# Transformer block with state-space and differential attention mixers and expert-routed feed-forward

A Trainium2 kernel in raw Bass, and a series of changes to it. Each change is traced through the code, then its result is given.

The kernel keeps its SBUF data in one arena and orders five engine programs with hand-written semaphores. The sync queue streams weight chunks into slots, the tensor engine multiplies them, and outside the loop over experts the scalar engine drains PSUM banks 0 to 3 (`p_ready`, `p_free`), and the vector engine drains banks 4 to 7 (`x_ready`, `x_free`). The Pool queue loads other operands, computes powers and stores results. The feed-forward part loops over 16 experts with six weight slots: gate and up products land in banks 0 to 3, a Silu into `sg` and a multiply into `hT` follow, and the down products in banks 4 and 5 are copied into `yT_p` and `yT_s`. In that loop `gu_ready`, `sg_ready`, `h_done0`, `h_done1`, `d_ready0`, `d_ready1`, `d_free0` and `d_free1` hand the banks, `sg` and `hT` from one engine to the next.

## The inputs

The reference program's inputs, by name, type and shape:

~~~text
x_prompt: float32 [1, 128, 1024]
x_sample: float32 [1, 256, 1024]
cache_k: float32 [1, 1, 128, 8, 128]
cache_v: float32 [1, 1, 128, 8, 128]
state_ssd: float32 [1, 1, 2, 32, 64, 128]
c: float32 [1, 1024]
c_ctx: float32 [1024]
w_ada: float32 [1, 1024, 6144]
b_ada: float32 [1, 6144]
g_pre_mix: float32 [1, 1024]
g_post_mix: float32 [1, 1024]
g_pre_ffn: float32 [1, 1024]
g_post_ffn: float32 [1, 1024]
w_in: float32 [1, 1024, 10304]
lam_q1: float32 [1, 64]
lam_k1: float32 [1, 64]
lam_q2: float32 [1, 64]
lam_k2: float32 [1, 64]
w_subln: float32 [1, 128]
conv_w: float32 [1, 3, 3072]
conv_b: float32 [1, 3072]
dt_bias: float32 [1, 2, 32]
a_log: float32 [1, 2, 32]
d_skip: float32 [1, 32]
w_ssd_norm: float32 [1, 2048]
w_o_attn: float32 [1, 1024, 1024]
w_o_ssd: float32 [1, 2048, 1024]
w_out: float32 [1, 1024, 1024]
w_router: float32 [1, 1024, 16]
w_gate: float32 [1, 16, 1024, 2048]
w_up: float32 [1, 16, 1024, 2048]
w_down: float32 [1, 16, 2048, 1024]
~~~

## The kernel

This version passes the check below. Parts that the changes do not touch are left out, as marked.

~~~python
import math
from contextlib import ExitStack
import numpy as np
import concourse.bass as bass
from concourse import mybir
F32 = mybir.dt.float32
U32 = mybir.dt.uint32
ALU = mybir.AluOpType
ACT = mybir.ActivationFunctionType
AX = mybir.AxisListType
P = 128
NT = 3
NTOK = NT * P
D = 1024
KT = D // P
EPS = 1e-6
CW = 512
A_HEADS, A_HD, A_VD = 8, 64, 128
S_INNER, S_HEADS, S_HD, S_GROUPS, S_STATE = 2048, 32, 64, 4, 128
S_HPG = S_HEADS // S_GROUPS
NE, CAP_P, CAP_S, D_FF = 16, 16, 32, 2048
CAP = CAP_P + CAP_S
LAM_INIT = 0.8 - 0.6 * math.exp(-0.3 * 0)
# ... lines 24 to 26 left out
PAD = NTOK + 1
TOK = (0, P + 1, 2 * P + 1)
FF_SLOTS = 6
C_ID, C_TF, C_TB, C_PM, C_ON, C_COS, C_SIN, C_IO, C_END = 0, 128, 256, 384, 512, 640, 896, 1152, 1154
# ... lines 31 to 54 left out
    def __init__(self, eng, sem):
        self.eng, self.sem, self.n = eng, sem, 0
    def do(self, ins):
        self.n += 1
        return ins.then_inc(self.sem, 1)
    def settle(self):
        self.eng.wait_ge(self.sem, self.n)
def build(nc, t_in, t_out, consts, scratch):
    ctx = ExitStack()
    with ctx:
        arena = ctx.enter_context(nc.sbuf_tensor("arena", [P, 53184], F32))
        psum = ctx.enter_context(nc.psum_tensor("psum", [P, 8, 512], F32))
        sems = {}
        def sem(name):
            if name not in sems:
                sems[name] = ctx.enter_context(nc.semaphore(name))
            return sems[name]
        def at(kib, *shape):
            n = int(np.prod(shape))
            off = int(kib * 256)
            assert off + n <= 53184, (kib, shape)
            v = arena[:, off:off + n]
            if len(shape) == 1:
                return v
            names = "abcd"[:len(shape)]
            return v.rearrange(f"p ({' '.join(names)}) -> p {' '.join(names)}",
                               **{k: s for k, s in zip(names[1:], shape[1:])})
        slots = [at(16 * s, KT, CW) for s in range(FF_SLOTS)]
        cst = at(96, C_END)
        ident, tri_f, tri_b = cst[:, C_ID:C_ID + P], cst[:, C_TF:C_TF + P], cst[:, C_TB:C_TB + P]
        perm, ones = cst[:, C_PM:C_PM + P], cst[:, C_ON:C_ON + P]
        cos_t, sin_t = cst[:, C_COS:C_COS + 2 * P], cst[:, C_SIN:C_SIN + 2 * P]
        iota = cst[:, C_IO:C_IO + 2]
        sm = [101.0]
        def small(*shape):
            v = at(sm[0], *shape)
            sm[0] += int(np.prod(shape)) / 256
            assert sm[0] <= 110
            return v
        vec_a = small(96)
        vec_b = small(113)
        cond = small(KT, 2)
        mod = small(48, 2)
        aff1 = small(2 * KT, 2)
        aff2 = small(2 * KT, 2)
        gpost = small(2 * KT, 2)
        dt_w = at(203.5, KT, 64)
        dt_bias, a_neg = small(64), small(64)
        d_skip = small(S_HEADS)
        dt, cs, e_cs, dec_dt = small(NT, 64), small(NT, 64), small(NT, 64), small(NT, 64)
        e_tot, t_tot, tmp_a = small(NT, 64), small(NT, 64), small(NT, 64)
        lam_in, lam_t = small(4, A_HD), small(8)
        stat = small(48)
        neg_max, row_max, row_sum, inv_sum = small(2, 2), small(2, 2), small(2, 2), small(2, 2)
        route = small(4)
        h1T = at(110, KT, NTOK)
        mergedT = at(122, KT, NTOK)
        x0 = at(32, NT, D)
        rows_a, rows_b = at(44, P), at(44.5, P)
        junk0, junk1 = at(46, D), at(50, D)
        raw2 = at(32, 2, PAD + 2)
        conv2 = at(35.25, 2, PAD)
        th = at(38.5, 512)
        xs = at(40.5, 4, PAD)
        xTM = at(46.75, NT, 512)
        zs2 = at(52.75, 2, NT, 512)
        h0raw = at(64.75, 2, 4, P)
        h0T = at(68.75, 2, 512)
        hT1 = at(72.75, 2, 512)
        xdec = at(76.75, 2, 512)
        y1 = at(80.75, 2, 512)
        ytmp = at(84.75, 512)
        junk = at(86.75, 512)
        cbm = at(88.75, 2, 2, P)
        st_out = at(90.75, 2, 512)
        BC = at(134, 8, PAD)
        BTM = at(146.25, NT, 512)
        oT = at(152.25, 16, NTOK)
        csT = at(152.25, 2, NT, P)
        ebuf = at(176.25, 4, S_HPG, P)
        gsT = at(192.25, KT, NTOK)
        qT = at(134, A_HEADS, NTOK)
        kT = at(146, A_HEADS, 512)
        vT = at(162, 4, D)
        oTa = at(178, A_HEADS, NTOK)
        gaT = at(190, KT, NTOK)
        k_out = at(202, D)
# ... lines 142 to 173 left out
        def cols(w, c, k=0):
            return w[k * D:(k + 1) * D, c:c + CW].rearrange("(k p) n -> p k n", p=P)
        chunks = []
        def add(w, c, k=0):
            chunks.append(cols(w, c, k))
# ... lines 179 to 198 left out
        NM = len(chunks)
        assert NM % 2 == 0
        AT = {}
        units = [(g, t) for g in range(S_GROUPS) for t in range(NT)]
        def beside(g, t):
            if g + 1 < S_GROUPS:
                return [[("x", g + 1, 0), ("x", g + 1, 1)], [("x", g + 1, 2), ("x", g + 1, 3)],
                        [("z", g + 1, 0), ("z", g + 1, 1), ("z", g + 1, 2)]][t]
            return [[("g", i) for i in range(3)], [("g", i) for i in range(3, 6)], [("g", 6), ("g", 7)]][t]
        block = ctx.enter_context(nc.Block())
        @block.tensor
        def _(pe):
            n_p, n_x, n_w, n_t = [0], [0], [0], [0]
            AT["chunk_end"] = []
            def p_written():
                pe.wait_ge(sem("p_free"), n_p[0])
            def x_written():
                pe.wait_ge(sem("x_free"), n_x[0])
            def p_bank(k=1):
                n = n_p[0]
                n_p[0] += k
                if n + k > 4:
                    pe.wait_ge(sem("p_free"), n + k - 4)
                return psum[:, n % 4] if k == 1 else None
            def p_done(mm):
                mm.then_inc(sem("p_ready"), 1)
            def x_bank():
                n = n_x[0]
                n_x[0] += 1
                if n >= 4:
                    pe.wait_ge(sem("x_free"), n - 3)
                return psum[:, 4 + n % 4]
            def x_done(mm):
                mm.then_inc(sem("x_ready"), 1)
            def chunk():
                n = n_w[0]
                n_w[0] += 1
                pe.wait_ge(sem(f"w_in_slot{n % 2}"), 16 * (n // 2 + 1))
                return slots[n % 2]
            def chunk_used():
                AT["chunk_end"].append(("p_ready", n_p[0]))
            def cm_tile(w, ct, src=None, last=False):
                src = h1T if src is None else src
                b = p_bank()
                for k in range(KT):
                    mm = pe.matmul(b[:, 0:NTOK], w[:, k, ct * P:(ct + 1) * P], src[:, k, :],
                                   start=k == 0, stop=k == KT - 1)
                p_done(mm)
                if last:
                    chunk_used()
            def tm_tile(w, t, src=None, last=False):
                src = h1T if src is None else src
                b = p_bank()
                for k in range(KT):
                    mm = pe.matmul(b[:, :], src[:, k, t * P:(t + 1) * P], w[:, k, :],
                                   start=k == 0, stop=k == KT - 1)
                p_done(mm)
                if last:
                    chunk_used()
            def ada():
                w = chunk()
                b = p_bank()
                for ct in range(4):
                    for k in range(KT):
                        mm = pe.matmul(b[:, 2 * ct:2 * ct + 2], w[:, k, ct * P:(ct + 1) * P], cond[:, k, :],
                                       start=k == 0, stop=k == KT - 1)
                p_done(mm)
                chunk_used()
            def transposes(pairs):
                b = x_bank()
                at_ = 0
                for src in pairs:
                    rows, width = src.shape[0], int(np.prod(src.shape[1:]))
                    mm = pe.transpose(b[0:width, at_:at_ + rows], src, ident[0:rows, 0:rows])
                    at_ += rows
                x_done(mm)
# ... lines 275 to 348 left out
            def back_to_cm(u):
                pe.wait_ge(sem("yn_ready"), u + 1)
                transposes([y1[:, u % 2, c * P:(c + 1) * P] for c in range(4)])
# ... lines 352 to 427 left out
            def rope(i):
                pe.wait_ge(sem("p_free"), AT["q"] + i + 1)
                b = x_bank()
                x_done(pe.matmul(b[:, 0:2 * P], perm, rope_raw[:, i % 2, :], start=True, stop=True))
# ... lines 432 to 457 left out
            NA = len(pairs)
# ... lines 459 to 465 left out
            def key_blocks(t):
                return [(0, 0)] if t == 0 else [(b_, b_ + 1) for b_ in range(3)]
# ... lines 468 to 526 left out
                                   start=k == 0, stop=k == KT - 1)
            x_done(mm)
            pe.wait_ge(sem("affin_ready"), 1)
            transposes([affin[:, t, :] for t in range(NT)])
            for i, n in ((0, NE * CAP_P), (1, NE * CAP_S)):
                pe.wait_ge(sem("idx_ready"), i + 1)
                b = x_bank()
                x_done(pe.matmul(b[:, 0:n], ones[0:NE, :], idx_blk[0:NE, 0:n], start=True, stop=True))
            x_written()
            for k in range(KT):
                b = x_bank()
                x_done(pe.matmul(b[:, 0:NE * CAP_P], xn[:, 0, k * P:(k + 1) * P], S_p, start=True, stop=True))
                b = x_bank()
                pe.matmul(b[:, :], xn[:, 1, k * P:(k + 1) * P], S_s[:, 0, :], start=True, stop=False)
                x_done(pe.matmul(b[:, :], xn[:, 2, k * P:(k + 1) * P], S_s[:, 1, :], start=False, stop=True))
            pe.wait_ge(sem("SG_ready"), NT)
            for j in range(4):
                transposes([SG_s[:, t, j * P:(j + 1) * P] for t in range(2)])
            transposes([SG_p[:, j * P:(j + 1) * P] for j in range(2)])
            AT["ffn_x"] = n_x[0]
            pe.wait_ge(sem("x_free"), n_x[0])
            pe.wait_ge(sem("p_free"), n_p[0])
            with pe.Fori(0, NE) as e:
                pe.wait_ge(sem("xe_ready"), e + 1)
                for c in range(12):
                    s = (c + 2) % FF_SLOTS
                    pe.wait_ge(sem(f"ff_slot{s}"), e * 32 + 16 * (c // 6 + 1))
                    w = slots[s]
                    if c < 8:
                        j, up = c // 2, c % 2
                        bank = psum[:, 2 * up + j % 2]
                        if not up:
                            pe.wait_ge(sem(f"h_done{j % 2}"), e * 2 + j // 2)
                        for ct in range(4):
                            for k in range(KT):
                                mm = pe.matmul(bank[:, ct * CAP:(ct + 1) * CAP], w[:, k, ct * P:(ct + 1) * P],
                                               xe[:, k, :], start=k == 0, stop=k == KT - 1)
                        mm.then_inc(sem("gu_ready" if up else "ff_used"), 1)
                    else:
                        j, k2 = (c - 8) // 2, c % 2
                        bank = psum[:, 4 + j]
                        if c == 8:
                            pe.wait_ge(sem("h_done0"), e * 2 + 2)
                            pe.wait_ge(sem("h_done1"), e * 2 + 2)
                        if not k2:
                            pe.wait_ge(sem(f"d_free{j}"), e)
                        for ct in range(4):
                            for k in range(KT):
                                mm = pe.matmul(bank[:, ct * CAP:(ct + 1) * CAP], w[:, k, ct * P:(ct + 1) * P],
                                               hT[:, k2 * KT + k, :], start=k2 == 0 and ct == 0 and k == 0,
                                               stop=k2 == 1 and k == KT - 1, skip_group_check=True)
                        mm.then_inc(sem(f"d_ready{j}" if k2 else "ff_used"), 1)
            pe.wait_ge(sem("d_free0"), NE)
            pe.wait_ge(sem("d_free1"), NE)
            for j in range(6):
                for kk in range(2):
                    sl = yT_s[:, :, 4 * j:4 * j + 4] if j < 4 else yT_p[:, :, 8 * (j - 4):8 * (j - 4) + 8]
                    transposes([sl[:, 4 * kk + q].rearrange("p e c -> p (e c)") for q in range(4)])
            x_written()
            spread()
            for t in range(NT):
                for half in range(2):
                    b = p_bank()
                    js = (4, 5) if t == 0 else (0, 1, 2, 3)
                    for j in js:
                        lt = Gt[:, 4, (j - 4) * P:(j - 3) * P] if t == 0 else Gt[:, j, (t - 1) * P:t * P]
                        mm = pe.matmul(b[:, :], lt, ye[:, j, half * 512:(half + 1) * 512],
                                       start=j == js[0], stop=j == js[-1])
                    p_done(mm)
        @block.sync
        def _(sp):
            sp.dma_start(cst, consts).then_inc(sem("const_in"), 16)
            for n, src in enumerate(chunks):
                if n >= 2:
                    name, value = AT["chunk_end"][n - 2]
                    sp.wait_ge(sem(name), value)
                sp.dma_start(slots[n % 2], src).then_inc(sem(f"w_in_slot{n % 2}"), 16)
            wg, wu, wd = t_in["w_gate"][0], t_in["w_up"][0], t_in["w_down"][0]
            def expert_chunk(e, c):
                w, c0, k0 = ((wg, wu)[c % 2], c // 2, 0) if c < 8 else (wd, (c - 8) // 2, c % 2)
                return w[e, k0 * D:(k0 + 1) * D, c0 * CW:(c0 + 1) * CW].rearrange("(k p) n -> p k n", p=P)
            def load(e, c):
                s = (c + 2) % FF_SLOTS
                sp.dma_start(slots[s], expert_chunk(e, c)).then_inc(sem(f"ff_slot{s}"), 16)
            def wait_used(e, c):
                if c >= 8 and c % 2:
                    sp.wait_ge(sem(f"d_ready{(c - 8) // 2}"), e + 1)
                elif c % 2:
                    sp.wait_ge(sem("gu_ready"), e * 4 + (c // 2 + 1))
                else:
                    sp.wait_ge(sem("ff_used"), e * 6 + (c // 2 + 1))
# ... lines 618 to 633 left out
        def _(pool):
            def rows(dst, at_, src, n, s):
                pool.dma_start(dst[at_:at_ + n, :], src.rearrange("(a p) -> a p", p=P)).then_inc(sem(s), 16)
# ... lines 637 to 652 left out
            pool.dma_start(dt_w, w_in[:, DT0:DT0 + 64].rearrange("(k p) n -> p k n", p=P)).then_inc(sem("dtw_in"), 16)
            pool.memset(stat[:, 40:41], -0.5).then_inc(sem("pool_const"), 1)
            pool.wait_ge(sem("pool_const"), 1)
            def power(out, src, waits):
                pool.wait_ge(sem(waits[0]), waits[1])
                pool.tensor_tensor(out, src, stat[:, 40:41], ALU.pow).then_inc(sem("pow_done"), 1)
            def store(dst, src, waits):
                pool.wait_ge(sem(waits[0]), waits[1])
                n_store[0] += 1
                pool.dma_start(dst, src).then_inc(sem("stored"), 16)
            for t in range(NT):
                power(stat[:, t:t + 1], stat[:, 4 + t:5 + t], ("ms_ready", t + 1))
            pool.wait_ge(sem("x_free"), AT["csT"])
            pool.dma_start(scratch.rearrange("d t h l -> h d t l"), csT[0:32]).then_inc(sem("csT_out"), 16)
            pool.wait_ge(sem("csT_out"), 16)
            def load_cs(n):
                g, t = units[n // 2]
                if n >= 4:
                    pool.wait_ge(sem("x_ready"), AT["y"][n // 2 - 2])
                pool.dma_start(ebuf[:, n % 4].rearrange("p h l -> p (h l)"),
                               scratch[n % 2, t, S_HPG * g:S_HPG * (g + 1), :].rearrange("h l -> (h l)")
                               .partition_broadcast(P)).then_inc(sem(f"cs_in{n % 4}"), 16)
            state = t_in["state_ssd"][0, 0]
            new_state = t_out["state"][0, 0]
            def load_h0(g):
                if g:
                    pool.wait_ge(sem("x_ready"), AT["h0"][g - 1])
                for d in range(2):
                    pool.dma_start(h0raw[:, d], state[d, S_HPG * g:S_HPG * (g + 1)].rearrange(
                        "(c a) p n -> (a p) c n", a=2)).then_inc(sem(f"h0_in_d{d}"), 16)
# ... lines 683 to 685 left out
            for u, (g, t) in enumerate(units):
                if t == 0:
                    if g + 1 < S_GROUPS:
                        load_h0(g + 1)
                    for d in range(2):
                        store(new_state[d, S_HPG * g:S_HPG * (g + 1)].rearrange("(c a) p n -> (a p) c n", a=2),
                              st_out[:, d].rearrange("p (c n) -> p c n", n=P), ("x_free", AT["st"][2 * g + d]))
                power(stat[:, 8 + u % 2:9 + u % 2], stat[:, 10 + u % 2:11 + u % 2], ("yms_ready", u + 1))
                if u + 2 < len(units):
                    load_cs(2 * u + 4)
# ... lines 696 to 702 left out
            for i in range(A_HEADS * NT):
                power(stat[:, 12 + i % 4:13 + i % 4], stat[:, 16 + i % 4:17 + i % 4], ("oms_ready", i + 1))
            pool.wait_ge(sem("p_ready"), AT["attn"])
            pool.dma_start(x[:, 0, :], t_in["x_prompt"][0]).then_inc(sem("x_again"), 16)
            pool.dma_start(x[:, 1:3, :], t_in["x_sample"][0].rearrange("(t p) d -> p t d", p=P)).then_inc(sem("x_again"), 16)
            for t in range(NT):
                power(stat[:, 20 + t:21 + t], stat[:, 24 + t:25 + t], ("ms2_ready", t + 1))
            pool.dma_start(wr, t_in["w_router"][0].rearrange("(k p) n -> p k n", p=P)).then_inc(sem("wr_in"), 16)
            for t in range(NT):
                power(stat[:, t:t + 1], stat[:, 4 + t:5 + t], ("ms3_ready", t + 1))
            for t in range(NT):
                power(stat[:, 20 + t:21 + t], stat[:, 24 + t:25 + t], ("ms4_ready", t + 1))
            store(t_out["xp"][0], x[:, 0, :], ("out_ready", 1))
            for t in (1, 2):
# ... lines 717 to 719 left out
        def _(act):
            n_p, n_t, n_c = [0], [0], [0]
            use_of_conv = []
            def p_take():
                n = n_p[0]
                n_p[0] += 1
                act.wait_ge(sem("p_ready"), n + 1)
                return psum[:, n % 4]
            def p_free(ins):
                return ins.then_inc(sem("p_free"), 1)
            def t_write():
                if n_t[0]:
                    act.wait_ge(sem("t_used"), n_t[0])
                n_t[0] += 1
# ... lines 734 to 736 left out
            for t in range(NT):
                if t:
                    act.wait_ge(sem("sq_ready"), t)
                act.activation(junk0, x0[:, t, :], ACT.Square, accum_out=stat[:, 32 + t:33 + t]).then_inc(sem("sq_ready"), 1)
            def ada(j):
                b = p_take()
                p_free(act.activation(mod[:, 4 * j:4 * j + 4, :].rearrange("p a b -> p (a b)"), b[:, 0:8], ACT.Copy))
            for j in range(4):
                ada(j)
            def conv_in(i, ch):
                b = p_take()
                r, cc = raw2[:, i % 2], conv2[:, i % 2]
                if i >= 2:
                    act.wait_ge(sem("t_used"), use_of_conv[i - 2])
                act.activation(r[:, 1:P + 1], b[:, 0:P], ACT.Copy)
                p_free(act.activation(r[:, P + 2:PAD + 1], b[:, P:NTOK], ACT.Copy))
                act.wait_ge(sem("p_free"), n_p[0])
                act.activation(cc, r[:, 1:PAD + 1], ACT.Identity, scale=vec_b[:, 24 + ch:25 + ch],
                               bias=vec_b[:, 72 + ch:73 + ch]).then_inc(sem("conv_in"), 1)
            def conv_tanh(i):
                act.wait_ge(sem("conv_mid"), i + 1)
                t_write()
                use_of_conv.append(n_t[0])
                act.activation(th[:, 0:PAD], conv2[:, i % 2], ACT.Tanh).then_inc(sem("t_ready"), 1)
            def z_in(g, t):
                b = p_take()
                p_free(act.activation(zs2[:, g % 2, t, :], b[:, :], ACT.Copy, scale=0.5))
                return n_p[0]
            def z_tanh(g, t, n):
                act.wait_ge(sem("p_free"), n)
                t_write()
                act.activation(th, zs2[:, g % 2, t, :], ACT.Tanh).then_inc(sem("t_ready"), 1)
# ... lines 769 to 791 left out
            for lo, n in ((0, 1), (1, 2)):
                b = p_take()
                p_free(act.activation(dt[:, lo:lo + n, :], b[:, 0:64 * n].rearrange("p (t h) -> p t h", h=64), ACT.Copy))
            act.wait_ge(sem("dt_abs"), 1)
            act.activation(t_tot, tmp_a, ACT.Exp).then_inc(sem("dt_exp"), 1)
# ... lines 797 to 804 left out
            act.wait_ge(sem("lam_dot"), 1)
            act.activation(lam_t[:, 2:4], lam_t[:, 0:2], ACT.Exp).then_inc(sem("lam_exp"), 1)
            for u, (g, t) in enumerate(units):
                for d in range(2):
# ... lines 809 to 813 left out
                act.wait_ge(sem("y_ready"), u + 1)
                act.activation(junk, y1[:, u % 2, :], ACT.Square, accum_out=stat[:, 36 + u % 2:37 + u % 2]).then_inc(sem("ysq_ready"), 1)
            for i in range(KT):
                b = p_take()
                if i >= 2:
                    act.wait_ge(sem("merged_ready"), i - 1)
                else:
                    act.wait_ge(sem("ssd_over"), 1)
                p_free(act.activation(proj_tmp[:, i % 2, :], b[:, 0:NTOK], ACT.Copy, scale=0.5))
            for j in range(4, 12):
                ada(j)
            for i in range(2 * A_HEADS):
# ... lines 826 to 831 left out
                dst = qT[:, h, 0:P] if i < A_HEADS else kT[:, h, 0:P]
                act.activation(dst, b[:, 0:P], ACT.Copy)
                p_free(act.activation(rope_raw[:, i % 2, :], b[:, P:NTOK], ACT.Copy))
            for j in range(2):
                for t in range(NT):
                    b = p_take()
                    vb = 0 if t == 0 else t + 1
                    p_free(act.activation(vT[:, vb, j * CW:(j + 1) * CW], b[:, :], ACT.Copy))
            for i in range(KT):
                b = p_take()
                p_free(act.activation(gaT[:, i, :], b[:, 0:NTOK], ACT.Tanh, scale=0.5))
            for i in range(A_HEADS * NT):
                kn = P if i % NT == 0 else NTOK
                act.wait_ge(sem("nmax_ready"), i + 1)
                if i >= 2:
                    act.wait_ge(sem("a_ready"), i - 1)
                for m in range(2):
                    b = p_take()
                    p_free(act.activation(prob[:, i % 2, m, 0:kn], b[:, 0:kn], ACT.Exp, scale=A_HD ** -0.5,
                                          bias=neg_max[:, i % 2, m:m + 1], accum_out=row_sum[:, i % 2, m:m + 1]))
            for i in range(KT):
                b = p_take()
                if i >= 2:
                    act.wait_ge(sem("merged_ready"), KT + i - 1)
                p_free(act.activation(proj_tmp[:, i % 2, :], b[:, 0:NTOK], ACT.Copy, scale=0.5))
            act.wait_ge(sem("x_free"), AT["oTa"])
            for j in range(2):
                for t in range(NT):
                    b = p_take()
                    p_free(act.activation(y[:, t, j * CW:(j + 1) * CW], b[:, :], ACT.Copy))
            act.wait_ge(sem("p_free"), n_p[0])
            act.wait_ge(sem("attn_over"), 1)
            for t in range(NT):
                act.activation(xn[:, t, :], y[:, t, :], ACT.Square, accum_out=stat[:, 32 + t:33 + t]).then_inc(sem("sq_ready"), 1)
            for t in range(NT):
                act.wait_ge(sem("xnew_ready"), t + 1)
                act.activation(xn[:, t, :], x[:, t, :], ACT.Square, accum_out=stat[:, 32 + t:33 + t]).then_inc(sem("sq_ready"), 1)
            act.wait_ge(sem("lgm_ready"), 1)
            act.activation(lg, lg, ACT.Exp).then_inc(sem("lge_ready"), 1)
            with act.Fori(0, NE) as e:
                for j in range(4):
                    act.wait_ge(sem("gu_ready"), e * 4 + (j + 1))
                    act.wait_ge(sem(f"h_done{j % 2}"), e * 2 + j // 2)
                    act.activation(sg[:, j % 2, :], psum[:, j % 2, 0:4 * CAP], ACT.Silu).then_inc(sem("sg_ready"), 1)
                for j in range(2):
                    act.wait_ge(sem(f"d_ready{j}"), e + 1)
                    out = psum[:, 4 + j, 0:4 * CAP].rearrange("p (a c) -> p a c", c=CAP)
                    act.activation(yT_p[:, 4 * j:4 * j + 4, bass.ds(e, 1), :].rearrange("p a b c -> p a (b c)"),
                                   out[:, :, 0:CAP_P], ACT.Copy)
                    act.activation(yT_s[:, 4 * j:4 * j + 4, bass.ds(e, 1), :].rearrange("p a b c -> p a (b c)"),
                                   out[:, :, CAP_P:CAP], ACT.Copy).then_inc(sem(f"d_free{j}"), 1)
            for t in range(NT):
                for half in range(2):
                    b = p_take()
                    p_free(act.activation(y[:, t, half * 512:(half + 1) * 512], b[:, :], ACT.Copy))
                act.wait_ge(sem("p_free"), n_p[0])
                if t:
                    act.wait_ge(sem("sq_ready"), 9 + t)
                act.activation(last_junk, y[:, t, :], ACT.Square,
                               accum_out=stat[:, 32 + t:33 + t]).then_inc(sem("sq_ready"), 1)
        @block.vector
        def _(dve):
            c = Count(dve, sem("dve_step"))
            n_x, n_t, n_c = [0], [0], [0]
            z_at = {}
            def x_take():
                n = n_x[0]
                n_x[0] += 1
                dve.wait_ge(sem("x_ready"), n + 1)
                return psum[:, 4 + n % 4]
            def x_free(ins):
                return ins.then_inc(sem("x_free"), 1)
            def link(ins):
                c.do(ins)
                c.settle()
            def x_settle():
                dve.wait_ge(sem("x_free"), n_x[0])
            def wide(v, n):
                return v.unsqueeze(2).broadcast_to([v.shape[0], v.shape[1], n])
            b = x_take()
            x_free(dve.tensor_copy(vec_a, b[:, 0:96]))
            b = x_take()
            dve.tensor_scalar(vec_b[:, 0:96], b[:, 0:96], 0.5, None, ALU.mult)
            dve.tensor_scalar(vec_b[:, 112:113], b[:, 112:113], 1.0 - LAM_INIT, None, ALU.mult)
            x_free(dve.tensor_copy(vec_b[:, 96:112], b[:, 96:112]))
            x_settle()
            dve.wait_ge(sem("cond_t"), 1)
            link(dve.tensor_scalar(junk1[:, 16:32], vec_a[:, 80:96], 0.5, None, ALU.mult))
            dve.scalar_tensor_tensor(cond.rearrange("p k c -> p c k"), junk1[:, 0:16].rearrange("p (c k) -> p c k", c=2),
                                     1.0, junk1[:, 16:32].rearrange("p (c k) -> p c k", c=2), ALU.add, ALU.mult)\
               .then_inc(sem("cond_ready"), 1)
            def normalise(out_of, src_of, m, r, signal, done, sq):
                for t in range(NT):
                    dve.wait_ge(sem("sq_ready"), sq + t + 1)
                    dve.tensor_scalar(stat[:, m + t:m + t + 1], stat[:, 32 + t:33 + t], 1.0 / D, EPS, ALU.mult, ALU.add)\
                       .then_inc(sem(signal), 1)
                for t in range(NT):
                    dve.wait_ge(sem("pow_done"), pw[0] + t + 1)
                    dve.tensor_scalar(out_of(t), src_of(t), stat[:, r + t:r + t + 1], None, ALU.mult)\
                       .then_inc(sem(done), 1)
                pw[0] += NT
# ... lines 933 to 935 left out
            link(dve.tensor_tensor(lam_in[:, 0:4:2, :], lam_in[:, 0:4:2, :], lam_in[:, 1:4:2, :], ALU.mult))
            dve.tensor_reduce(lam_t[:, 0:2], lam_in[:, 0:4:2, :], AX.X, ALU.add).then_inc(sem("lam_dot"), 1)
            def add_bias(lo, hi):
                link(dve.tensor_tensor(mod[:, lo:hi, :], mod[:, lo:hi, :], wide(vec_a[:, lo:hi], 2), ALU.add))
            def affine(dst, sc, sh, gain):
                dve.scalar_tensor_tensor(dst[:, 0:KT, :], mod[:, sc:sc + KT, :], 1.0, wide(vec_a[:, gain:gain + KT], 2),
                                         ALU.add, ALU.mult)
                link(dve.tensor_copy(dst[:, KT:2 * KT, :], mod[:, sh:sh + KT, :]))
            dve.wait_ge(sem("p_free"), 4)
            add_bias(0, 16)
            affine(aff1, 8, 0, 48)
            dve.memset(lam_t[:, 7:8], 0.0)
            def to_cm(dst, aff):
                for k in range(KT):
                    b = x_take()
                    dve.tensor_scalar(dst[:, k, 0:P], b[:, 0:P], aff[:, k, 0:1], aff[:, KT + k, 0:1], ALU.mult, ALU.add)
                    x_free(dve.tensor_scalar(dst[:, k, P:NTOK], b[:, P:NTOK], aff[:, k, 1:2], aff[:, KT + k, 1:2],
                                             ALU.mult, ALU.add))
# ... lines 954 to 958 left out
            def conv_mid(i, ch):
                dve.wait_ge(sem("conv_in"), i + 1)
                r, cc = raw2[:, i % 2], conv2[:, i % 2]
                link(dve.scalar_tensor_tensor(cc, r[:, 0:PAD], vec_b[:, ch:ch + 1], cc, ALU.mult, ALU.add))
                dve.scalar_tensor_tensor(cc, r[:, 2:PAD + 2], vec_b[:, 48 + ch:49 + ch], cc, ALU.mult, ALU.add)\
                   .then_inc(sem("conv_mid"), 1)
            def conv_out(i, dst):
                dve.wait_ge(sem("t_ready"), n_t[0] + 1)
                n_t[0] += 1
                dve.scalar_tensor_tensor(dst, th[:, 0:PAD], 1.0, conv2[:, i % 2], ALU.add, ALU.mult)\
                   .then_inc(sem("t_used"), 1)
            def z_out(g, t):
                dve.wait_ge(sem("t_ready"), n_t[0] + 1)
                n_t[0] += 1
                z_ = zs2[:, g % 2, t, :]
                dve.scalar_tensor_tensor(z_, th, 1.0, z_, ALU.add, ALU.mult).then_inc(sem("t_used"), 1)
                z_at[g, t] = n_t[0]
# ... lines 976 to 1027 left out
            dve.wait_ge(sem("lam_exp"), 1)
            link(dve.tensor_tensor(lam_t[:, 4:5], lam_t[:, 3:4], lam_t[:, 2:3], ALU.subtract))
            link(dve.tensor_scalar(lam_t[:, 4:5], lam_t[:, 4:5], LAM_INIT, None, ALU.subtract))
            def decayed(d, t, g):
                dve.tensor_tensor(xdec[:, d].rearrange("p (h e) -> p h e", e=S_HD),
                                  xTM[:, t].rearrange("p (h e) -> p h e", e=S_HD),
                                  wide(dec_dt[:, t, 32 * d + 8 * g:32 * d + 8 * g + 8], S_HD), ALU.mult)\
                   .then_inc(sem("xdec_ready"), 1)
            def mean_square(u):
                dve.wait_ge(sem("ysq_ready"), u + 1)
                dve.tensor_scalar(stat[:, 10 + u % 2:11 + u % 2], stat[:, 36 + u % 2:37 + u % 2], 1.0 / 512, EPS,
                                  ALU.mult, ALU.add).then_inc(sem("yms_ready"), 1)
            def rstd_of(u):
                dve.wait_ge(sem("pow_done"), pw[0] + 1)
                pw[0] += 1
                dve.tensor_scalar(y1[:, u % 2, :], y1[:, u % 2, :], stat[:, 8 + u % 2:9 + u % 2], None, ALU.mult)\
                   .then_inc(sem("yn_ready"), 1)
            def o_out(u):
                g, t = units[u]
                b = x_take()
                for c_ in range(4):
                    last = dve.tensor_scalar(oT[:, 4 * g + c_, t * P:(t + 1) * P], b[:, c_ * P:(c_ + 1) * P],
                                             vec_b[:, 96 + 4 * g + c_:97 + 4 * g + c_], None, ALU.mult)
                x_free(last)
# ... lines 1052 to 1130 left out
            x_settle()
            dve.memset(lam_t[:, 6:7], 0.0).then_inc(sem("ssd_over"), 1)
            for i in range(KT):
                dve.wait_ge(sem("p_free"), AT["gs"] + i + 1)
# ... lines 1135 to 1157 left out
            NA = A_HEADS * NT
            keys = lambda i: P if i % NT == 0 else NTOK
            for i in range(NA + 3):
# ... lines 1161 to 1167 left out
                if 1 <= i <= NA:
# ... lines 1169 to 1171 left out
                    link(dve.reciprocal(inv_sum[:, j % 2, :], row_sum[:, j % 2, :]))
                    c.do(dve.tensor_tensor(inv_sum[:, j % 2, 1:2], inv_sum[:, j % 2, 1:2], lam_t[:, 4:5], ALU.mult))
                    link(dve.tensor_scalar(amix[:, j % 2, 0:n], prob[:, j % 2, 0, 0:n], inv_sum[:, j % 2, 0:1], None, ALU.mult))
                    dve.scalar_tensor_tensor(amix[:, j % 2, 0:n], prob[:, j % 2, 1, 0:n], inv_sum[:, j % 2, 1:2],
                                             amix[:, j % 2, 0:n], ALU.mult, ALU.add).then_inc(sem("a_ready"), 1)
                if i >= 3:
                    j = i - 3
                    dve.wait_ge(sem("pow_done"), pw[0] + 1)
                    pw[0] += 1
                    dve.tensor_scalar(o_sb[:, j % 4, :], o_sb[:, j % 4, :], stat[:, 12 + j % 4:13 + j % 4], None, ALU.mult)\
                       .then_inc(sem("on_ready"), 1)
                if 1 <= i <= NA:
# ... lines 1184 to 1186 left out
                if 2 <= i <= NA + 1:
# ... lines 1188 to 1191 left out
                    dve.tensor_tensor_reduce(out=o_junk, in0=o_sb[:, j % 4, :], in1=o_sb[:, j % 4, :],
                                             scale=1.0 / A_VD, scalar=EPS, op0=ALU.mult, op1=ALU.add,
                                             accum_out=stat[:, 16 + j % 4:17 + j % 4]).then_inc(sem("oms_ready"), 1)
                    dve.wait_ge(sem("oms_ready"), j + 1)
                if i >= 3:
# ... lines 1197 to 1216 left out
            spread(0)
            dve.memset(lam_t[:, 6:7], 0.0).then_inc(sem("attn_over"), 1)
            def residual(m, r, signal, done, sq):
                for t in range(NT):
                    dve.wait_ge(sem("sq_ready"), sq + t + 1)
                    dve.tensor_scalar(stat[:, m + t:m + t + 1], stat[:, 32 + t:33 + t], 1.0 / D, EPS, ALU.mult, ALU.add)\
                       .then_inc(sem(signal), 1)
                for t in range(NT):
                    dve.wait_ge(sem("pow_done"), pw[0] + t + 1)
                    link(dve.scalar_tensor_tensor(y[:, t, :], y[:, t, :], stat[:, r + t:r + t + 1],
                                                  Gb[:, min(t, 1), :], ALU.mult, ALU.mult))
                    dve.tensor_tensor(x[:, t, :], x[:, t, :], y[:, t, :], ALU.add).then_inc(sem(done), 1)
# ... lines 1229 to 1236 left out
            x_settle()
            link(dve.tensor_reduce(route[:, 0:NT], lg, AX.X, ALU.max))
            dve.tensor_tensor(lg, lg, wide(route[:, 0:NT], NE), ALU.subtract).then_inc(sem("lgm_ready"), 1)
            dve.wait_ge(sem("lge_ready"), 1)
            link(dve.tensor_reduce(route[:, 0:NT], lg, AX.X, ALU.add))
            link(dve.reciprocal(route[:, 0:NT], route[:, 0:NT]))
            dve.tensor_tensor(affin, lg, wide(route[:, 0:NT], NE), ALU.mult).then_inc(sem("affin_ready"), 1)
            b = x_take()
            x_free(dve.tensor_copy(affT[0:NE, :], b[0:NE, 0:NTOK]))
# ... lines 1246 to 1250 left out
                    link(dve.max(m8, a_))
                    c.do(dve.max_index(idx_u[0:NE, o + 8 * r:o + 8 * r + 8], m8, a_))
                    c.settle()
                    link(dve.match_replace(a_, m8, a_, -1.0))
                link(dve.tensor_copy(idx_f[0:NE, o:o + cap], idx_u[0:NE, o:o + cap]))
            for i, (cap, o) in enumerate(((CAP_P, 0), (CAP_S, CAP_P))):
                n = NE * cap
                iv = idx_f[0:NE, o:o + cap].unsqueeze(1).broadcast_to([NE, NE, cap])
                if i:
                    dve.wait_ge(sem("x_ready"), n_x[0])
                dve.tensor_tensor(idx_blk[0:NE, 0:n].rearrange("p (e c) -> p e c", c=cap), iv,
                                  wide(ident[0:NE, 0:NE], cap), ALU.mult).then_inc(sem("idx_ready"), 1)
                b = x_take()
                for tt in range(1 + i):
                    dst, dg = (S_s[:, tt, :], SG_s[:, tt, :]) if i else (S_p, SG_p)
                    last = dve.tensor_scalar(dst, b[:, 0:n], iota[:, tt:tt + 1], None, ALU.is_equal)
                    if tt == i:
                        x_free(last)
                        x_settle()
                    else:
                        link(last)
                    dve.tensor_tensor(dg.rearrange("p (e c) -> p e c", c=cap), dst.rearrange("p (e c) -> p e c", c=cap),
                                      wide(affin[:, i + tt, :], cap), ALU.mult).then_inc(sem("SG_ready"), 1)
            for k in range(KT):
                for cnd, (cap, o) in enumerate(((CAP_P, 0), (CAP_S, CAP_P))):
                    b = x_take()
                    x_free(dve.tensor_scalar(xeT[:, k, :, o:o + cap], b[:, 0:NE * cap].rearrange("p (e c) -> p e c", c=cap),
                                             aff2[:, k, cnd:cnd + 1], aff2[:, KT + k, cnd:cnd + 1], ALU.mult, ALU.add))
            for j in range(5):
                b = x_take()
                x_free(dve.tensor_copy(Gt[:, j, :], b[:, 0:2 * P]))
            x_settle()
            with dve.Fori(0, NE) as e:
                dve.wait_ge(sem("gu_ready"), e * 4)
                dve.tensor_copy(xe, xeT[:, :, bass.ds(e, 1), :].rearrange("p a b c -> p a (b c)")).then_inc(sem("xe_ready"), 1)
                for j in range(4):
                    dve.wait_ge(sem("sg_ready"), e * 4 + (j + 1))
                    dve.tensor_tensor(hT[:, 4 * j:4 * j + 4, :].rearrange("p a c -> p (a c)"), sg[:, j % 2, :],
                                      psum[:, 2 + j % 2, 0:4 * CAP], ALU.mult).then_inc(sem(f"h_done{j % 2}"), 1)
            for j in range(6):
                for kk in range(2):
                    b = x_take()
                    x_free(dve.tensor_copy(ye[:, j, kk * 512:(kk + 1) * 512], b[:, :]))
            spread(KT)
            residual(24, 20, "ms4_ready", "out_ready", 9)
    return nc
def kernel(**inputs):
    import numpy as _np
    import concourse.bacc as _bacc
    from concourse import mybir as _mybir
    from concourse.bass_utils import run_bass_kernel_spmd as _run
    names = ["x_prompt", "x_sample", "cache_k", "cache_v", "state_ssd", "c", "c_ctx", "w_ada", "b_ada",
             "g_pre_mix", "g_post_mix", "g_pre_ffn", "g_post_ffn", "w_in", "lam_q1", "lam_k1", "lam_q2", "lam_k2",
             "w_subln", "conv_w", "conv_b", "dt_bias", "a_log", "d_skip", "w_ssd_norm", "w_o_attn", "w_o_ssd",
             "w_out", "w_router", "w_gate", "w_up", "w_down"]
    nc = _bacc.Bacc("TRN2", target_bir_lowering=False, num_devices=1)
    arrays, t_in, t_out = {}, {}, {}
    f32 = _mybir.dt.float32
    for name in names:
        a = _np.ascontiguousarray(inputs[name])
        arrays["in_" + name] = a
        t_in[name] = nc.dram_tensor("in_" + name, a.shape, f32, kind="ExternalInput").ap()
    arrays["shape_consts"] = shape_constants()
    consts = nc.dram_tensor("shape_consts", (P, C_END), f32, kind="ExternalInput").ap()
    outs = {"xp": (1, P, D), "xs": (1, 2 * P, D), "k": (1, 1, P, A_HEADS, 2 * A_HD),
            "v": (1, 1, P, A_HEADS, A_VD), "state": (1, 1, 2, S_HEADS, S_HD, S_STATE)}
    for name, shape in outs.items():
        t_out[name] = nc.dram_tensor("out_" + name, shape, f32, kind="ExternalOutput").ap()
    scratch = nc.dram_tensor("cs_rows", (2, NT, S_HEADS, P), f32, kind="Internal").ap()
# ... lines 1320 to 1323 left out
~~~

## The check

Each version is built for the chip and then run in the instruction-level simulator with its race detector on. The run must end, and the outputs must be finite and agree with the reference within bounds. A version can fail by a data race (a PSUM bank conflict among them), a semaphore race, a deadlock, NaN or inf, wrong values, a read of memory that it has not written, or a refusal by the build. The simulator fills memory that was never written with NaN and refuses most reads of bytes that still belong to an earlier tile.

## Change 1, to the kernel above

~~~diff
--- before.py
+++ after.py
@@ -106,7 +106,7 @@
         lam_in, lam_t = small(4, A_HD), small(8)
         stat = small(48)
         neg_max, row_max, row_sum, inv_sum = small(2, 2), small(2, 2), small(2, 2), small(2, 2)
-        route = small(4)
+        route = small(8)
         h1T = at(110, KT, NTOK)
         mergedT = at(122, KT, NTOK)
         x0 = at(32, NT, D)
@@ -556,7 +556,7 @@
                         j, up = c // 2, c % 2
                         bank = psum[:, 2 * up + j % 2]
                         if not up:
-                            pe.wait_ge(sem(f"h_done{j % 2}"), e * 2 + j // 2)
+                            pe.wait_ge(sem(f"h_done{j % 2}"), e * 2 + (j // 2 + 1))
                         for ct in range(4):
                             for k in range(KT):
                                 mm = pe.matmul(bank[:, ct * CAP:(ct + 1) * CAP], w[:, k, ct * P:(ct + 1) * P],
@@ -566,18 +566,18 @@
                         j, k2 = (c - 8) // 2, c % 2
                         bank = psum[:, 4 + j]
                         if c == 8:
-                            pe.wait_ge(sem("h_done0"), e * 2 + 2)
-                            pe.wait_ge(sem("h_done1"), e * 2 + 2)
+                            pe.wait_ge(sem("h_done0"), e * 2 + 3)
+                            pe.wait_ge(sem("h_done1"), e * 2 + 3)
                         if not k2:
-                            pe.wait_ge(sem(f"d_free{j}"), e)
+                            pe.wait_ge(sem(f"d_free{j}"), e + 1)
                         for ct in range(4):
                             for k in range(KT):
                                 mm = pe.matmul(bank[:, ct * CAP:(ct + 1) * CAP], w[:, k, ct * P:(ct + 1) * P],
                                                hT[:, k2 * KT + k, :], start=k2 == 0 and ct == 0 and k == 0,
                                                stop=k2 == 1 and k == KT - 1, skip_group_check=True)
                         mm.then_inc(sem(f"d_ready{j}" if k2 else "ff_used"), 1)
-            pe.wait_ge(sem("d_free0"), NE)
-            pe.wait_ge(sem("d_free1"), NE)
+            pe.wait_ge(sem("d_free0"), NE + 1)
+            pe.wait_ge(sem("d_free1"), NE + 1)
             for j in range(6):
                 for kk in range(2):
                     sl = yT_s[:, :, 4 * j:4 * j + 4] if j < 4 else yT_p[:, :, 8 * (j - 4):8 * (j - 4) + 8]
@@ -868,6 +868,8 @@
                 act.activation(xn[:, t, :], x[:, t, :], ACT.Square, accum_out=stat[:, 32 + t:33 + t]).then_inc(sem("sq_ready"), 1)
             act.wait_ge(sem("lgm_ready"), 1)
             act.activation(lg, lg, ACT.Exp).then_inc(sem("lge_ready"), 1)
+            for j in range(2):
+                act.activation(route[:, 4 + j:5 + j], stat[:, 32 + j:33 + j], ACT.Copy).then_inc(sem(f"d_free{j}"), 1)
             with act.Fori(0, NE) as e:
                 for j in range(4):
                     act.wait_ge(sem("gu_ready"), e * 4 + (j + 1))
@@ -1280,8 +1282,9 @@
                 b = x_take()
                 x_free(dve.tensor_copy(Gt[:, j, :], b[:, 0:2 * P]))
             x_settle()
+            for j in range(2):
+                dve.memset(lam_t[:, 5 + j:6 + j], 0.0).then_inc(sem(f"h_done{j}"), 1)
             with dve.Fori(0, NE) as e:
-                dve.wait_ge(sem("gu_ready"), e * 4)
                 dve.tensor_copy(xe, xeT[:, :, bass.ds(e, 1), :].rearrange("p a b c -> p a (b c)")).then_inc(sem("xe_ready"), 1)
                 for j in range(4):
                     dve.wait_ge(sem("sg_ready"), e * 4 + (j + 1))
~~~

The change primes `h_done0`, `h_done1`, `d_free0` and `d_free1` with one increment each, raises the tensor engine's waits on them by one, and removes the vector engine's `gu_ready` wait before the copy into `xe`. Two things are to be checked: whether `xe` is rewritten only after the previous expert's matmuls have read it, and whether the scalar engine's unchanged `h_done` wait leaves `sg` protected until its reader finishes.

Only the chunks with `c < 8` read `xe`. The last of them for expert e-1 is up chunk 3, which raises `gu_ready` to 4e. The Silu for that chunk waits for 4e and raises `sg_ready` to 4e, and the vector engine waits for that value in its `j` = 3 step before it comes round to the copy into `xe`. The Trainium skill's TensorE page has matmuls complete in program order, so all eight chunks have been read by then.

The Silu for chunk `j` overwrites `sg[:, j % 2, :]`. Its own wait, `e * 2 + j // 2`, is one short now that a memset supplies one increment. It also waits for `gu_ready`, raised by up chunk `j`, and the tensor engine reaches that chunk only past its gate wait of `e * 2 + (j // 2 + 1)`. That count is the memset plus every earlier multiply of the same parity, so the last reader of the half is done.

The raised counts are all met: 1 + 2e + 2 on each `h_done` at `c == 8`, and 1 + 16 on each `d_free` after the loop.

Verdict: it passes the check.

Result: the version passed the check.

## Change 2, on top of change 1

~~~diff
--- before.py
+++ after.py
@@ -873,7 +873,7 @@
             with act.Fori(0, NE) as e:
                 for j in range(4):
                     act.wait_ge(sem("gu_ready"), e * 4 + (j + 1))
-                    act.wait_ge(sem(f"h_done{j % 2}"), e * 2 + j // 2)
+                    act.wait_ge(sem(f"h_done{j % 2}"), e * 2 + (j // 2 + 1))
                     act.activation(sg[:, j % 2, :], psum[:, j % 2, 0:4 * CAP], ACT.Silu).then_inc(sem("sg_ready"), 1)
                 for j in range(2):
                     act.wait_ge(sem(f"d_ready{j}"), e + 1)
~~~

The change raises by one the scalar engine's wait on `h_done0` and `h_done1` before each Silu into `sg`. Two things are to be checked: whether the new count is always reached without needing the Silu that waits for it, and whether that count means the vector engine has finished reading the half of `sg` about to be overwritten.

`h_done0` and `h_done1` each get one increment from a memset before the vector engine's loop, then one per multiply: `j` = 0 and 2 feed the first, `j` = 1 and 3 the second. Ahead of the multiply for chunk `j` of expert e, the matching semaphore therefore receives 1 + 2e + `j // 2` increments. The scalar engine now asks for exactly that number. For e = 0 and `j` = 0 or 1 the memset alone supplies it; later the last unit comes from the multiply two chunks back, which needs an earlier Silu. The tensor engine also waits for the same number before gate chunk `j`, ahead of the `gu_ready` that this Silu awaits first. The new wait closes no circle.

The half `sg[:, j % 2, :]` is read by multiplies of the same parity only. The multiply for the present chunk waits for `sg_ready` at `e * 4 + (j + 1)`, which this Silu raises, so it cannot contribute to the count early. The full number therefore means that every earlier reader of that half has completed, and the overwrite is safe.

Verdict: it passes the check.

Result: the version passed the check.

## Change 3, to the kernel above

This one passes the check and is taken as given; later changes start from it.

~~~diff
--- before.py
+++ after.py
@@ -106,7 +106,7 @@
         lam_in, lam_t = small(4, A_HD), small(8)
         stat = small(48)
         neg_max, row_max, row_sum, inv_sum = small(2, 2), small(2, 2), small(2, 2), small(2, 2)
-        route = small(4)
+        route = small(8)
         h1T = at(110, KT, NTOK)
         mergedT = at(122, KT, NTOK)
         x0 = at(32, NT, D)
~~~

## Change 4, on top of change 3

~~~diff
--- before.py
+++ after.py
@@ -556,7 +556,7 @@
                         j, up = c // 2, c % 2
                         bank = psum[:, 2 * up + j % 2]
                         if not up:
-                            pe.wait_ge(sem(f"h_done{j % 2}"), e * 2 + j // 2)
+                            pe.wait_ge(sem(f"h_done{j % 2}"), e * 2 + (j // 2 + 1))
                         for ct in range(4):
                             for k in range(KT):
                                 mm = pe.matmul(bank[:, ct * CAP:(ct + 1) * CAP], w[:, k, ct * P:(ct + 1) * P],
@@ -868,6 +868,8 @@
                 act.activation(xn[:, t, :], x[:, t, :], ACT.Square, accum_out=stat[:, 32 + t:33 + t]).then_inc(sem("sq_ready"), 1)
             act.wait_ge(sem("lgm_ready"), 1)
             act.activation(lg, lg, ACT.Exp).then_inc(sem("lge_ready"), 1)
+            for j in range(2):
+                act.activation(route[:, 4 + j:5 + j], stat[:, 32 + j:33 + j], ACT.Copy).then_inc(sem(f"d_free{j}"), 1)
             with act.Fori(0, NE) as e:
                 for j in range(4):
                     act.wait_ge(sem("gu_ready"), e * 4 + (j + 1))
~~~

The change raises the tensor engine's `h_done` wait before each gate chunk by one, and adds two scalar-engine copies into `route` that each increment one `d_free` semaphore before the expert loop. Two things are to be checked: whether the tensor engine's `d_free` waits still mean the previous expert's output has been read from PSUM, and whether `h_done0` and `h_done1` can reach the counts the first expert needs.

Each `d_free{j}` now gets one increment from an added Copy and one per expert, while the tensor engine still waits for `e` and, after the loop, `NE`. At expert e the added Copy and e-1 experts already give e, so that wait no longer covers expert e-1. Inside the loop the `c == 8` waits cover the bank, through Silus queued behind those Copies on ScalarE's FIFO queue. After the loop 1 + 15 gives 16, so the transposes could start before expert 15 is copied. That is a fault, but it lies behind every expert.

At e = 0, `c` = 0 the tensor engine waits for `h_done0` to reach 0 + (0 // 2 + 1) = 1. The semaphore stands at 0, and its increments come from the multiplies into `hT`. The first multiply waits for `sg_ready` 1; the Silu that raises it waits for `gu_ready` 1; `gu_ready` rises with chunk `c` = 1, which the tensor engine issues only after chunk 0. The circle closes in the first expert, before the other fault can be met.

Verdict: it deadlocks.

Result: the version deadlocked.

~~~text
DeadlockException: Deadlock detected!
simulate(): machine quiescent with 44 timeline(s) still parked — deadlock:
  core 0 I-2658: parked on DeviceAcquire { device: Engine { engine: PE, component: WAIT_STAGE }, role: OTHER, parts: DeviceParts { mask: 65535, mode: 0 } }
  core 0 I-2658: parked on SemWait { wait: SyncWait { sync_type: semaphore, id: 134, ant_name: Some("h_done0"), wait_mode: sem_ge_reg, wait_value: None, wait_reg: Some("PE_tmp_2655") }, receive_overhead_ns: 29 }
  core 0 I-2659: parked on DeviceAcquire { device: Engine { engine: PE, component: WAIT_STAGE }, role: OTHER, parts: DeviceParts { mask: 65535, mode: 0 } }
  core 0 I-2660: parked on DeviceAcquire { device: Engine { engine: PE, component: WAIT_STAGE }, role: OTHER, parts: DeviceParts { mask: 65535, mode: 0 } }
[cut]
~~~
